# A change to a kernel

A Trainium2 kernel in raw Bass. Each change is traced through the code before it is run; then its result is given, and at the end why.

## The inputs

From the reference program:

~~~python
D_MODEL = 1024
BATCH = 1
SEQ = 512
DEPTH = 2
CHUNK = 64
Q_BLOCK = 128
N_HEADS = 8
QK_NOPE_DIM = 128
QK_ROPE_DIM = 64
V_HEAD_DIM = 128
Q_LORA_RANK = 512
KV_LORA_RANK = 256
ROPE_THETA = 10000.0
MAX_POS_OFFSET = 16384
CONV_WIDTH = 3
D_FF = ((8 * D_MODEL // 3 + 255) // 256) * 256
RMS_EPS = 1e-6
N_MLA_LAYERS = (DEPTH + 1) // 2
N_CONV_LAYERS = DEPTH // 2
MLA_IN_DIM = Q_LORA_RANK + KV_LORA_RANK + QK_ROPE_DIM
kernel_name = "hybrid_mla_shortconv_swiglu_trunk"
_drawn_inputs = setup_inputs
def setup_inputs(seed: int = 0) -> dict:
    key = jax.random.key(seed)
    ks = jax.random.split(key, 24)
    def w(k, shape, fan_in):
        return jax.random.normal(k, shape, jnp.float32) * (fan_in ** -0.5)
    def gain(k, shape):
        return 1.0 + 0.05 * jax.random.normal(k, shape, jnp.float32)
    x = jax.random.normal(ks[0], (BATCH, SEQ, D_MODEL), jnp.float32)
    offset = jax.random.randint(ks[1], (BATCH, 1), 0, MAX_POS_OFFSET, dtype=jnp.int32)
    positions = (offset + jnp.arange(SEQ, dtype=jnp.int32)[None, :]).astype(jnp.int32)
    L_a, L_b = N_MLA_LAYERS, N_CONV_LAYERS
    return {
        "x": x,
        "positions": positions,
        "mla_norm": gain(ks[2], (L_a, D_MODEL)),
        "mla_w_in": w(ks[3], (L_a, D_MODEL, MLA_IN_DIM), D_MODEL),
        "mla_g_cq": gain(ks[4], (L_a, Q_LORA_RANK)),
        "mla_g_ckv": gain(ks[5], (L_a, KV_LORA_RANK)),
        "mla_w_uq": w(ks[6], (L_a, Q_LORA_RANK, N_HEADS * (QK_NOPE_DIM + QK_ROPE_DIM)), Q_LORA_RANK),
        "mla_w_ukv": w(ks[7], (L_a, KV_LORA_RANK, N_HEADS * (QK_NOPE_DIM + V_HEAD_DIM)), KV_LORA_RANK),
        "mla_w_o": w(ks[8], (L_a, N_HEADS * V_HEAD_DIM, D_MODEL), N_HEADS * V_HEAD_DIM),
        "conv_norm": gain(ks[9], (L_b, D_MODEL)),
        "conv_w_in": w(ks[10], (L_b, D_MODEL, 3 * D_MODEL), D_MODEL),
        "conv_w": w(ks[11], (L_b, CONV_WIDTH, D_MODEL), CONV_WIDTH),
        "conv_w_out": w(ks[12], (L_b, D_MODEL, D_MODEL), D_MODEL),
        "ffn_norm": gain(ks[13], (DEPTH, D_MODEL)),
        "ffn_w_gate": w(ks[14], (DEPTH, D_MODEL, D_FF), D_MODEL),
        "ffn_w_up": w(ks[15], (DEPTH, D_MODEL, D_FF), D_MODEL),
        "ffn_w_down": w(ks[16], (DEPTH, D_FF, D_MODEL), D_FF),
        "final_norm": gain(ks[17], (D_MODEL,)),
    }
def setup_inputs(seed=0):
    import zlib
    import numpy as np
    out = dict(_drawn_inputs(seed))
    spreads = {}
    factors = {'mla_norm': 3.256,
     'mla_g_cq': 5.611,
     'mla_g_ckv': 3.639,
     'ffn_norm': 3.196,
     'conv_norm': 4.398}
    for name, (base, spread) in spreads.items():
        noise = np.random.default_rng([zlib.crc32(name.encode()), seed]).standard_normal(out[name].shape)
        drawn = base * np.exp(spread * noise) if base else spread * noise
        out[name] = __import__('jax').numpy.asarray(drawn.astype(out[name].dtype))
    for name, factor in factors.items():
        out[name] = (out[name] * factor).astype(out[name].dtype)
    return out
~~~

## The kernel

This version passes the check below. Parts that the changes do not touch are left out, as marked.

~~~python
from collections import Counter
from contextlib import ExitStack, contextmanager
import math
import numpy as np
import concourse.bass as bass
from concourse import mybir
F32 = mybir.dt.float32
F32R = mybir.dt.float32r
I32 = mybir.dt.int32
ALU = mybir.AluOpType
ACT = mybir.ActivationFunctionType
AX_X = mybir.AxisListType.X
ds = bass.ds
P = 128
SEQ = 512
TOK = SEQ // P
D = 1024
KD = D // P
HEADS, NOPE, ROPE, VDIM = 8, 128, 64, 128
QRANK, KVRANK = 512, 256
KQ, KKV = QRANK // P, KVRANK // P
# ... lines 22 to 25 left out
SCALE = 1.0 / math.sqrt(NOPE + ROPE)
HALF = ROPE // 2
SLOT = KD * 2 * P
PAIRS = HEADS // 2
DOWN_K = [range(0, 8), range(8, 16), range(16, KF)]
UQ_N = KQ * 2 * (NOPE + ROPE)
UKV_N = KKV * 2 * (NOPE + VDIM)
DOWN_N = [len(ks) * 2 * P for ks in DOWN_K]
DOWN_AHEAD = (DOWN_N * 3)[2:8]
VEC_ROWS = [("mla_norm", KD), ("mla_g_cq", KQ), ("mla_g_ckv", KKV), ("ffn_norm0", KD), ("conv_norm", KD),
            ("ffn_norm1", KD), ("final_norm", KD), ("conv_w", CONV * KD)]
VEC = {}
for _name, _rows in VEC_ROWS:
    VEC[_name] = sum(r for _, r in VEC_ROWS[:len(VEC)])
N_VEC = sum(r for _, r in VEC_ROWS)
FREQ, SIGN, HALF_PI, HEAD_MASK = N_VEC, N_VEC + 1, N_VEC + 2, N_VEC + 3
N_COLS = N_VEC + 5
PT_STEP = 3 * P
QN, QR = 0, 2 * SEQ
# ... lines 45 to 53 stand in the diff
BLOCK = K_PAIRS * P
X_B11, X_B12, X_B21, X_B22, X_T1, X_T2, X_T3, X_T4, X_FORMS = range(9)
X_PAIR = X_FORMS * HT
TILE_BYTES = SEQ * 4
PHASE = 256
PLACE = 32
SUMS_AT = [0, 6 * TILE_BYTES]
FORMS_AT = 12 * TILE_BYTES + PLACE
INNER_AT = FORMS_AT + 2 * K_PAIRS * X_PAIR * 4
INNER_HI_AT = PLACE
HELD = 5
MIXER_IN_AT = 2 * MID_TILES * TILE_BYTES + PLACE
MID_AT = [i * MID_TILES * TILE_BYTES + PLACE for i in range(2)]
# ... lines 67 to 73 stand in the diff
FIRST_K = ((0, 1), (1, 2), (2, 3), (3, 5), (5, KD))
FIRST_N = 3 * P
FIRST_PIECES = [(int(k0 >= 5), (k0 - 5 * (k0 >= 5)) * FIRST_N, (k1 - 5 * (k0 >= 5)) * FIRST_N) for k0, k1 in FIRST_K]
WARM_UP = 13
MASKED = -float(2.0 ** 93)
Q_BANKS, K_BANKS, V_BANKS, TURNED, HEAD_BANKS = (4, 5, 6), (1, 2), (4, 5), ((7, 0, 7, 0), (7, 0, 6, 0)), (3, 7)
LATENT_BANKS, KEY_BANK, CQ_BANKS = (4, 5), 6, (1, 2, 0, 3)
W_O_BANKS, DOWN_BANKS, CONV_OUT_BANKS = ((4, 5), (2, 6)), ((4, 5), (6, 7)), ((0, 1), (2, 3))
GATE_BANK, UP_BANK = 4, 0
LEFT_BANKS, HALF_BANKS = (4, 5, 7, 6), (7, 3)
ROUND_USES = dict(b0=6, b1=3, b2=3, b3=3, b4=2, b5=2, b6=2, b7=4)
# ... lines 85 to 93 left out
class Tally:
    def __init__(self):
        self.base, self.here, self.per, self.i = Counter(), Counter(), {}, None
    def add(self, name, k=1):
        self.here[name] += k
        return self.now(name)
# ... lines 100 to 104 left out
    def loop(self, engine, rounds, **per):
        self.base, self.here = self.base + self.here, Counter()
        with engine.Fori(0, rounds) as i:
            self.per, self.i = per, i
            yield i
            assert dict(+self.here) == per, (dict(self.here), per)
        self.base += Counter({k: v * rounds for k, v in per.items()})
        self.here, self.per, self.i = Counter(), {}, None
# ... lines 113 to 115 left out
def turned_view(t, h, qi):
    c0 = PT[h] + qi * P
    return t[:, c0:c0 + TOK * PT_STEP].rearrange("p (j c) -> p j c", j=TOK)[:, 0:qi + 1, 0:P]
def build(nc, x, head_in, positions, weights_in, out):
    with ExitStack() as ctx:
        def sb(name, cols, dt=F32):
            return ctx.enter_context(nc.sbuf_tensor(name, [P, cols], dt))
        def sem(name):
            return ctx.enter_context(nc.semaphore(name))
# ... lines 125 to 131 left out
        def placed(name, at, cols, dt=F32R):
            return nc.alloc_sbuf_tensor_at(name, [P, cols], dt, offset=arena_at + at)
        a_hi, a_lo = (placed(n, MIXER_IN_AT + i * KD * TILE_BYTES, KD * SEQ) for i, n in enumerate(("a_hi", "a_lo")))
        mid_hi, mid_lo = (placed(n, at, MID_TILES * SEQ) for n, at in zip(("mid_hi", "mid_lo"), MID_AT))
        oo_hi, oo_lo = (placed(n, at, HEADS * SEQ) for n, at in zip(("oo_hi", "oo_lo"), HEAD_OUT_AT))
        u_hi, u_lo = (placed(n, at, KD * SEQ) for n, at in zip(("u_hi", "u_lo"), CONV_AT))
        inner, inner_lo = placed("inner", INNER_AT, KF * SEQ, F32), placed("inner_lo", INNER_AT, KF * SEQ)
        inner_hi = placed("inner_hi", INNER_HI_AT, KF * SEQ)
        x_hi, x_lo = (placed(n, FORMS_AT + i * K_PAIRS * X_PAIR * 4, K_PAIRS * X_PAIR) for i, n in enumerate(("x_hi", "x_lo")))
        s_hi, s_lo = ([placed(f"{n}{s}", SUMS_AT[s] + i * 3 * BLOCK * 4, 3 * BLOCK) for s in range(2)]
                      for i, n in enumerate(("s_hi", "s_lo")))
        x_form = [placed(f"x_form{i}", SUMS_AT[i], X_PAIR, F32) for i in range(2)]
        conv_form = [placed(f"conv_form{i}", INNER_AT + i * X_PAIR * 4, X_PAIR, F32) for i in range(2)]
# ... lines 145 to 150 stand in the diff
        block_hi, block_lo = ([t[:, i * SLOT:(i + 1) * SLOT] for t in split_slots] for i in range(2))
        w_hi, w_lo = ([t[:, PLACE // 4 + i * SLOT:PLACE // 4 + (i + 1) * SLOT] for t in split_slots] for i in range(2))
        work = sb("work", 6 * SEQ)
        cos = sb("cos", SEQ)
        rstd = sb("rstd", SEQ)
        acc = sb("acc", SEQ)
        ident, ones = sb("ident", P), sb("ones", P)
        row_max, exp_bias, row_sum, row_inv = (placed(n, SOFTMAX_AT + 32 * i, 8, F32)
                                               for i, n in enumerate(("row_max", "exp_bias", "row_sum", "row_inv")))
# ... lines 160 to 162 left out
        bank = [ctx.enter_context(nc.psum_tensor(f"bank{b}", [P, SEQ], F32)) for b in range(8)]
        A, MID, HEAD_OUT = (a_hi, a_lo), (mid_hi, mid_lo), (oo_hi, oo_lo)
        CONV_IN, INNER, X = (u_hi, u_lo), (inner_hi, inner_lo), (x_hi, x_lo)
        TAIL_FORMS = list(zip(tail_hi, tail_lo))
        LATENT = tuple(t[:, CKV:CKV + KKV * SEQ] for t in HEAD_OUT)
        def tile(t, m, n=SEQ):
            return t[:, m * SEQ:m * SEQ + n]
        x_tokens = [work[:, j % 3 * D:(j % 3 + 1) * D] for j in range(TOK)]
        query_squares = [acc[:, :], sq[:, :], work[:, 3 * SEQ:4 * SEQ], work[:, 4 * SEQ:5 * SEQ]]
# ... lines 172 to 177 left out
            return t[:, h * HT:(h + 1) * HT]
        def y_half(j, half):
            return xT[:, j * D + half * SEQ:j * D + (half + 1) * SEQ]
        sums = work[:, 0:3 * BLOCK]
        rstd2 = tile(work, 3)
        mix_b, mix_y, mix_u = ([tile(mix, w + b) for b in range(2)] for w in (0, 2, 4))
        copies = [[t[:, g * HT:(g + 1) * HT] for t in (work[:, 5 * SEQ:6 * SEQ], acc, cos)] for g in range(2)]
        def gate_half(m, half):
            return work[:, (3 + m) * SEQ + half * HT:(3 + m) * SEQ + (half + 1) * HT]
# ... lines 187 to 192 stand in the diff
            return bank[TURNED[h][qi]][:, 0:(qi + 1) * P].rearrange("p (j c) -> p j c", c=P)
        x_loaded = [sem(f"x_loaded{i}") for i in range(len(FIRST_K))]
        positions_loaded = sem("positions_loaded")
        operands_half_read = sem("operands_half_read")
        raw_loaded = [sem(f"raw_loaded{s}") for s in range(2)]
        piece_loaded = [sem(f"piece_loaded{i}") for i in range(len(FIRST_PIECES))]
        piece_hi = sem("piece_hi")
        piece_split = [sem(f"piece_split{i}") for i in range(len(FIRST_PIECES))]
        tokens_loaded = [sem(f"tokens_loaded{j}") for j in range(TOK)]
# ... lines 202 to 212 left out
        query_squares_added = sem("query_squares_added")
        squares_added = sem("squares_added")
        stat_summed = sem("stat_summed")
        key_rotated = sem("key_rotated")
        key_rest, key_ready = sem("key_rest"), sem("key_ready")
        rotated = sem("rotated")
        token_scales = sem("token_scales")
        tile_summed = sem("tile_summed")
        rms_spread = sem("rms_spread")
# ... lines 222 to 228 stand in the diff
        max_ready = sem("max_ready")
        rotary_done = sem("rotary_done")
        first_query_done = sem("first_query_done")
        inverse_ready = sem("inverse_ready")
        probs_ready = sem("probs_ready")
        probs_turned = sem("probs_turned")
        head_done = sem("head_done")
        weighted = sem("weighted")
        half_summed, half_squared = sem("half_summed"), sem("half_squared")
# ... lines 238 to 254 left out
        def _(sp):
            T = Tally()
            def load_x(i):
                cols = slice(N_COLS + FIRST_K[i][0] * SEQ if i else 0, N_COLS + FIRST_K[i][1] * SEQ)
# ... lines 259 to 263 left out
            def loads(c0, rounds, sizes):
                per = len(sizes)
                with T.loop(sp, rounds, slot0=per // 2, slot1=per // 2) as i:
# ... lines 267 to 275 left out
            T.add("slot0")
            T.add("slot1")
# ... lines 278 to 284 left out
            c = loads(6, PAIRS - 1, [UQ_N, UKV_N])
# ... lines 286 to 295 left out
            for half, ready in ((1, right_ready), (0, left_ready)):
                sp.wait_ge(ready, TOK)
                sp.dma_start(out[(TOK - 1) * P:, half * SEQ:(half + 1) * SEQ], y_half(TOK - 1, half)).then_inc(out_stored, 16)
            sp.wait_ge(out_stored, 16 * (TOK + 1))
        @block.gpsimd
        def _(pool):
# ... lines 302 to 308 left out
            do(pool.memset(ident[:, :], 0.0))
            pool.affine_select(out=ident[:, :], in_=ident[:, :], compare_op=ALU.not_equal, fill=1.0, base=0,
                               pattern=[[-1, P]], channel_multiplier=1).then_inc(ident_made, 1)
            def add_query_squares(m):
                pool.wait_ge(squared, m + 1)
                if m > 1:
                    pool.wait_ge(query_squares_added, m - 1)
                pool.tensor_tensor(acc[:, :], acc[:, :], query_squares[m], ALU.add).then_inc(query_squares_added, 1)
            add_query_squares(1)
            key, turned_key, part = tile(work, 0), tile(work, 1), tile(work, 2)
            pool.wait_ge(trig_done, 3)
            pool.wait_ge(drained[KEY_BANK], 1)
            do(pool.tensor_tensor(turned_key, key, cos[:, :], ALU.mult))
# ... lines 322 to 327 stand in the diff
            def split(s, n=SLOT):
                pool.wait_ge(hi_split[s], T.add(f"slot{s}") - 1)
                pool.tensor_tensor(w_lo[s][:, 0:n], raw[s][:, 0:n], w_hi[s][:, 0:n], ALU.subtract).then_inc(w_split[s], 1)
            T = Tally()
            T.add("slot0", 3)
            T.add("slot1", 3)
            split(0, UQ_N)
            T.add("rope")
            with T.loop(pool, PAIRS - 1, slot0=1, slot1=1, rope=1):
                split(1, UKV_N)
                pool.wait_ge(rope_ready, T.add("rope"))
# ... lines 339 to 341 left out
        def _(pe):
# ... lines 343 to 347 left out
            def product(o, lhs, rhs, start, stop):
                pe.matmul(o, lhs[0], rhs[0], start=start, stop=False, skip_group_check=True)
                pe.matmul(o, lhs[0], rhs[1], start=False, stop=False, skip_group_check=True)
                return pe.matmul(o, lhs[1], rhs[0], start=False, stop=stop, skip_group_check=True)
# ... lines 352 to 374 left out
            def stat(b, tiles):
# ... lines 376 to 378 left out
                pe.matmul(bank[b][:, :], ones[:, :], acc[:, :], start=True, stop=True).then_inc(stat_summed, 1)
            def token_stat(b, squares):
                open_bank(b)
                for j in range(TOK):
                    mm = pe.matmul(bank[b][:, j:j + 1], squares[:, j * P:(j + 1) * P], ones[:, 0:1], start=True, stop=True)
                mm.then_inc(stat_summed, 1)
            def spread(b, diagonals):
                open_bank(b)
                for j in range(TOK):
                    pe.wait_ge(token_scales, T.add("scales"))
                    mm = pe.matmul(bank[b][:, j * P:(j + 1) * P], ones[:, :], diagonals[:, j * P:(j + 1) * P], start=True, stop=True)
                mm.then_inc(rms_spread, 1)
            pe.wait_ge(ones_made, 1)
            for _ in range(WARM_UP):
                pe.matmul(bank[7][:, 0:P], ones[:, :], ones[:, :], start=True, stop=True)
            T.add("slot0")
            T.add("slot1")
# ... lines 396 to 404 left out
            pe.wait_ge(w_split[0], T.add("slot0"))
# ... lines 406 to 414 left out
            pe.wait_ge(w_split[1], T.add("slot1"))
# ... lines 416 to 421 left out
            def key(s, h):
                b = K_BANKS[h]
                open_bank(b)
                for k in range(KKV):
                    mm = product(bank[b][:, :], slot(s, (k * 4 + h) * P), operand(LATENT, k), k == 0, k == KKV - 1)
# ... lines 427 to 429 left out
            def query(s, m, latents=None):
                b = Q_BANKS[m]
                open_bank(b)
                for k in range(KQ):
                    if latents is not None:
                        pe.wait_ge(drained[latents[k][0]], latents[k][1])
                    mm = product(bank[b][:, :], slot(s, (k * 3 + m) * P), operand(A, k), k == 0, k == KQ - 1)
# ... lines 437 to 442 left out
            def values(s):
                for j in range(TOK):
                    b = V_BANKS[j // 2]
                    if j % 2 == 0:
                        open_bank(b)
                    for k in range(KKV):
                        c = tuple(t[:, k * SEQ + j * P:k * SEQ + (j + 1) * P] for t in LATENT)
                        wv = tuple(t[:, (k * 4 + 2) * P:(k * 4 + 4) * P] for t in (w_hi[s], w_lo[s]))
                        mm = product(bank[b][:, j % 2 * 2 * VDIM:(j % 2 + 1) * 2 * VDIM], c, wv, k == 0, k == KKV - 1)
                mm.then_inc(chunk_done[s], 1)
            def scores():
# ... lines 454 to 459 stand in the diff
                    for qi in range(TOK):
                        L = (qi + 1) * P
# ... lines 462 to 473 stand in the diff
                    b = TURNED[h][qi]
                    open_bank(b)
                    for j in range(qi + 1):
                        p0 = PROB[h][qi] + j * P
                        tr = pe.transpose(bank[b][:, j * P:(j + 1) * P], work[:, p0:p0 + P], ident[:, :])
                    tr.then_inc(probs_turned, 1)
                return [(TURNED[h][qi], T.now(f"b{TURNED[h][qi]}")) for qi in tiles]
            def heads(turned, values_taken):
                for b, n in values_taken:
                    pe.wait_ge(drained[b], n)
                for h, o in enumerate(HEAD_BANKS):
# ... lines 485 to 487 left out
                    for j in range(TOK):
                        v0, p0, n = VV + (j * 2 + h) * VDIM, PT[h] + j * SEQ, SEQ - j * P
                        mm = product(bank[o][:, j * P:], tuple(t[:, v0:v0 + VDIM] for t in MID),
                                     tuple(t[:, p0:p0 + n] for t in MID), j == 0, j == TOK - 1)
                    mm.then_inc(head_done, 1)
            pe.wait_ge(w_split[0], T.add("slot0"))
            query(0, 2, query_latents)
            query(0, 0)
            query(0, 1)
            pe.wait_ge(w_split[1], T.add("slot1"))
            pe.wait_ge(operand_ready, made + KKV)
            made += KKV
            key(1, 0)
            key(1, 1)
            values(1)
# ... lines 503 to 511 stand in the diff
                query(0, 2)
                turn(0, (0, 1))
                query(0, 0)
                turned0 = turn(0, (2, 3))
                query(0, 1)
                turned1 = turn(1, (0, 1))
                pe.wait_ge(w_split[1], T.add("slot1"))
                key(1, 0)
                turned1 += turn(1, (2, 3))
                key(1, 1)
# ... lines 522 to 532 left out
            early, half = range(HEADS - 2), (HEADS - 2) // 2
            pe.wait_ge(w_split[0], T.add("slot0"))
# ... lines 535 to 538 left out
            pe.wait_ge(w_split[1], T.add("slot1"))
            output(1, 0, early[:half])
            turned1 = turn(1, (0, 1))
            output(1, 0, early[half:])
            turned1 += turn(1, (2, 3))
            heads((turned0, turned1), values_taken)
            output(1, 1, early[:half])
# ... lines 546 to 550 left out
            output(1, 1, early[half:])
# ... lines 552 to 584 left out
            def last_pair(c):
# ... lines 586 to 592 left out
                def half(h, n, k):
                    return product(bank[HALF_BANKS[h]][:, 0:HT], slot(s, (n * 2 + 1) * P),
                                   tuple(half_of(t, h) for t in operand(INNER, k)), k == 0, k == KF - 1)
                if c < 5:
                    for n, k in enumerate(ks):
                        whole(n, k)
                        half(0, n, k)
                        mm = half(1, n, k)
# ... lines 601 to 605 left out
                for h in range(2):
                    for n, k in enumerate(ks):
                        mm = half(h, n, k)
                    mm.then_inc((half_summed, chunk_done[s])[h], 1)
            def ffn(made, last=False):
# ... lines 611 to 614 left out
                with T.loop(pe, KF // 2 - 1, slot0=1, slot1=1, sums0=1, sums1=1, copied=6,
# ... lines 616 to 637 left out
                else:
                    with T.loop(pe, 2, slot0=3, slot1=3, b4=1, b5=1, b6=1, b7=1):
# ... lines 640 to 663 left out
            def token_sums(h):
                pe.wait_ge(half_squared, h + 1)
                for j in range(2 * h, 2 * h + 2):
                    for squares, first in ((acc, True), (tile(work, 5), False)):
                        mm = pe.matmul(bank[6][:, j:j + 1], squares[:, j * P:(j + 1) * P], ones[:, 0:1], start=first, stop=not first,
                                       skip_group_check=True)
                mm.then_inc(stat_summed, 1)
            def turn_right(h):
                for j in range(2 * h, 2 * h + 2):
                    open_bank(j)
                for m in range(KD // 2, KD):
                    pe.wait_ge(weighted, m + 1 + (h if m == KD - 1 else 0))
                    for j in range(2 * h, 2 * h + 2):
                        c = (m - KD // 2) * P
                        tr = pe.transpose(bank[j][:, c:c + P], final_x(m)[:, j * P:(j + 1) * P], ident[:, :])
                        if m == KD - 1:
                            tr.then_inc(right_turned, 1)
            def turn_left(j):
                b = LEFT_BANKS[j]
                open_bank(b)
                for m in range(KD // 2):
                    tr = pe.transpose(bank[b][:, m * P:(m + 1) * P], final_x(m)[:, j * P:(j + 1) * P], ident[:, :])
# ... lines 686 to 698 left out
        def _(act):
            T = Tally()
            def split(s, n=SLOT):
# ... lines 702 to 704 left out
                act.activation(w_hi[s][:, 0:n], raw[s][:, 0:n], ACT.Copy).then_inc(hi_split[s], 1)
# ... lines 706 to 711 left out
            def take(dst, src, scale=1.0):
                act.activation(dst, src, ACT.Copy, scale=scale).then_inc(hi_taken, 1)
# ... lines 714 to 720 left out
            def take_x(ms):
                for m in ms:
# ... lines 723 to 725 left out
                    take(tile(a_hi, m), tile(xT, m), gain("mla_norm", m))
            def first_split(i):
                act.wait_ge(piece_loaded[i], 16)
                act.activation(piece(w_hi, i), piece(raw, i), ACT.Copy).then_inc(piece_hi, 1)
            def idle_sqrt():
                act.activation(act_scratch[:, :], eps[:, :], ACT.Sqrt)
            act.wait_ge(ones_made, 1)
# ... lines 733 to 736 left out
            T.add("slot0")
            T.add("slot1")
# ... lines 739 to 754 left out
            act.activation(sq[:, :], bank[7][:, :], ACT.Copy).then_inc(drained[7], 1)
            act.wait_ge(rms_spread, 2)
            act.activation(rstd[:, :], bank[0][:, :], ACT.Copy).then_inc(drained[0], 1)
# ... lines 758 to 763 left out
            for t, b in enumerate(LATENT_BANKS):
                act.wait_ge(drained[b], T.add(f"b{b}"))
                take(tile(LATENT[0], t), tile(work, KQ + t))
# ... lines 767 to 769 left out
            def query_latents(ms):
                for m in ms:
                    take(tile(a_hi, m), bank[CQ_BANKS[m]][:, :], gain("mla_g_cq", m))
            act.wait_ge(operands_half_read, 1)
            query_latents(range(2))
            act.wait_ge(chunk_done[1], T.now("slot1"))
            query_latents(range(2, KQ))
            act.wait_ge(key_rotated, 1)
            take(tile(a_hi, KQ + KKV), tile(work, 1))
            split(1, UKV_N)
            act.wait_ge(key_rest, 1)
            for h in range(2):
                act.activation(tile(a_lo, KQ + KKV + h), tile(work, 2), ACT.Copy,
                               scale=vec[:, HEAD_MASK + h:HEAD_MASK + h + 1]).then_inc(key_ready, 1)
# ... lines 784 to 787 left out
            def keys():
                act.wait_ge(keys_done, T.add("keys"))
                for h, b in enumerate(K_BANKS):
                    take(tile(mid_hi[:, KN:], h), bank[b][:, :])
            def queries(s):
                for h in range(2):
# ... lines 794 to 797 left out
                    take(tile(mid_hi[:, QN:], h), bank[Q_BANKS[h]][:, :])
            def values(s):
                act.wait_ge(chunk_done[s], T.now(f"slot{s}"))
                for h, b in enumerate(V_BANKS):
                    take(tile(mid_hi[:, VV:], h), bank[b][:, :])
            def exps(h):
                for qi in range(TOK):
                    act.wait_ge(max_ready, T.add("max"))
                    k, L = h * TOK + qi, (qi + 1) * P
                    act.activation(work[:, PROB[h][qi]:PROB[h][qi] + L], bank[qi][:, 0:L], ACT.Exp, bias=exp_bias[:, k:k + 1],
                                   scale=query_scale[:, qi:qi + 1], accum_out=row_sum[:, k:k + 1]).then_inc(drained[qi], 1)
            def normalised(h):
                for qi in range(TOK):
                    act.wait_ge(inverse_ready, T.add("inverse"))
                    k, pr = h * TOK + qi, work[:, PROB[h][qi]:PROB[h][qi] + (qi + 1) * P]
                    act.activation(pr, pr, ACT.Copy, scale=row_inv[:, k:k + 1]).then_inc(probs_ready, 1)
            def turned(h, tiles):
                for qi in tiles:
                    act.wait_ge(probs_turned, T.add("turned"))
                    take(turned_view(mid_hi, h, qi), turned_bank(h, qi))
            def rotary_queries():
# ... lines 819 to 828 stand in the diff
            T.add("stat", 2)
            act.activation(act_scratch[:, :], eps[:, :], ACT.Exp)
            banks_used(dict(b1=1, b2=1, b4=2, b5=2, b6=1))
            with T.loop(act, PAIRS - 1, slot0=1, slot1=1, keys=1, query=1, max=8, inverse=8, turned=8, rotated=1, **ROUND_USES):
                exps(0)
                normalised(0)
                split(1, UKV_N)
                exps(1)
                normalised(1)
                turned(0, range(TOK))
                turned(1, (0, 1))
                queries(0)
                turned(1, (2, 3))
# ... lines 842 to 847 stand in the diff
            normalised(0)
            split(1)
            exps(1)
            normalised(1)
            turned(0, range(TOK))
            turned(1, range(TOK))
            banks_used(dict(b0=6, b1=2, b2=2, b3=3, b6=1, b7=4))
            def conv_scaled(k):
                if k > 1:
                    act.wait_ge(x_split, T.now("x") + k - 1)
                for h in range(2):
                    act.activation(tile(conv_form[k % 2], h), tile(xT, 2 * k + h), ACT.Copy, scale=gain("conv_norm", 2 * k + h)).then_inc(x_scaled, 1)
                T.add("scaled", 2)
            def conv_tail_hi(k):
                act.wait_ge(x_formed, T.add("formed_x"))
                act.activation(tail_hi[k][:, :], conv_form[k % 2][:, 2 * SEQ:X_PAIR], ACT.Copy).then_inc(x_hi_made, 1)
# ... lines 864 to 869 left out
            def residuals(banks, per, sizes, last=False, norm=None, also=None):
                chunks = KD // 2 * per
                for c in range(chunks):
# ... lines 873 to 880 left out
                    if c % per == per - 1:
                        for h, b in enumerate(banks[pair % len(banks)]):
# ... lines 883 to 886 left out
                            square(tile(xT, 2 * pair + h), tile(work, 4 + h), 2)
                    if also:
                        also(c)
            def x_operands(k, banks, norm, split_next):
                buf, half = x_form[k % 2], X_PAIR // 2
                def part_hi(n):
                    cols = slice(k * X_PAIR + n * half, k * X_PAIR + (n + 1) * half)
                    act.activation(x_hi[:, cols], buf[:, n * half:(n + 1) * half], ACT.Copy).then_inc(x_hi_made, 1)
# ... lines 895 to 898 left out
                for h, b in enumerate(banks):
                    act.wait_ge(drained[b], T.add(f"b{b}"))
                    act.activation(tile(buf, h), tile(xT, 2 * k + h), ACT.Copy, scale=gain(norm, 2 * k + h)).then_inc(x_scaled, 1)
                act.wait_ge(x_scaled, T.add("scaled", 2))
                part_hi(0)
                for h in range(2):
                    square(tile(xT, 2 * k + h), tile(work, 4 + h), 2)
# ... lines 906 to 911 left out
            def silu(m):
                act.wait_ge(gate_scaled, T.add("gated"))
                act.activation(tile(work, 3 + m), tile(work, 3 + m), ACT.Silu).then_inc(silu_done, 1)
            def blocks_hi(s):
# ... lines 916 to 918 left out
                act.activation(block_hi[s][:, :], raw[s][:, :], ACT.Copy).then_inc(hi_split[s], 1)
            def sums_hi_of(s):
                act.activation(s_hi[s][:, :], sums, ACT.Copy).then_inc(sums_hi[s], 1)
            def copy(g, n):
                b = (GATE_BANK, UP_BANK)[g] + (n == 5)
                act.wait_ge(product_done[n], T.add(f"p{n}"))
                act.activation(copies[g][(1, 5, 6).index(n)], bank[b][:, 0:HT], ACT.Copy).then_inc(product_copied, 1)
            def copy_last(g, s):
# ... lines 927 to 929 left out
                act.activation(copies[g][0], bank[b][:, 0:HT], ACT.Copy).then_inc(drained[b], 1)
# ... lines 931 to 957 left out
            def ffn(layer):
# ... lines 959 to 963 left out
                for m in range(2):
                    act.activation(tile(work, 3 + m), tile(work, 3 + m), ACT.Silu).then_inc(silu_done, 1)
# ... lines 966 to 969 left out
                with T.loop(act, rest - 2, slot0=1, slot1=1, formed0=1, formed1=1, p1=2, p5=2, p6=2, gated=2, b0=1, b2=1, b4=1, b6=1):
# ... lines 971 to 995 left out
            def taps(m):
                for b in range(2):
                    act.wait_ge(u_made, m + b + 1)
                    act.activation(mix_y[b], mix_u[b], ACT.Copy, scale=tap(CONV - 1, m + b)).then_inc(taps_started, 1)
# ... lines 1000 to 1017 left out
            def half_square(h):
# ... lines 1019 to 1021 left out
                act.activation(half_of(tile(work, 5), h), half_of(tile(xT, KD - 1), h), ACT.Square).then_inc(half_squared, 1)
# ... lines 1023 to 1026 left out
            def right(j):
                act.wait_ge(token_scaled, j // 2 + 1)
                act.wait_ge(right_turned, j + 1)
                act.activation(y_half(j, 1), bank[j][:, :], ACT.Copy, scale=query_scale[:, j:j + 1]).then_inc(right_ready, 1)
# ... lines 1031 to 1039 left out
        def _(v):
# ... lines 1041 to 1064 left out
            def normed(name, ms):
                for m in ms:
                    do(v.tensor_scalar(at(a_hi, m), at(xT, m), gain(name, m), None, ALU.mult))
                settle()
                for m in ms:
                    ready(v.scalar_tensor_tensor(at(a_lo, m), at(xT, m), gain(name, m), at(a_hi, m).bitcast(F32),
                                                 ALU.mult, ALU.subtract))
# ... lines 1072 to 1085 left out
            def scaled(m, b):
                drain(b, v.tensor_tensor(tile(work, m), bank[b][:, :], rstd[:, :], ALU.mult))
# ... lines 1088 to 1091 left out
            def rotate(dst, tmp, src, b=None):
                do(v.tensor_tensor(dst, src, cos[:, :], ALU.mult))
                for to, of in SWAPPED:
                    part = v.tensor_tensor(tmp[to, :], src[of, :], sin[of, :], ALU.mult)
# ... lines 1096 to 1099 left out
                        do(part)
                settle()
                v.tensor_tensor(dst, dst, tmp, ALU.add).then_inc(rotated, 1)
                T.add("rotated")
            def diagonals(dst, scale):
                for j in range(TOK):
                    v.tensor_scalar(dst[:, j * P:(j + 1) * P], ident[:, :], scale[:, j:j + 1], None, ALU.mult).then_inc(token_scales, 1)
            def small(instruction):
                do(instruction)
# ... lines 1109 to 1119 stand in the diff
            def x_rest(ms):
                for m in ms:
                    taken()
                    ready(v.scalar_tensor_tensor(tile(a_lo, m), tile(xT, m), gain("mla_norm", m), tile(a_hi, m).bitcast(F32),
                                                 ALU.mult, ALU.subtract))
            for i, ks in enumerate(FIRST_K):
                first_split(i)
                x_rest(range(*ks))
            T.add("slot0")
            T.add("slot1")
            angle, turns = cos[:, :], sin[:, :]
            def less_turns(unit):
                do(v.tensor_scalar(turns, angle, 1.0 / (2 * math.pi * unit), ROUND, ALU.mult, ALU.add))
# ... lines 1133 to 1135 left out
                for part in two_pi_parts():
                    do(v.scalar_tensor_tensor(angle, turns, -part * unit, angle, ALU.mult, ALU.add))
# ... lines 1138 to 1141 left out
            do(v.tensor_scalar(angle, angle, vec[:, FREQ:FREQ + 1], None, ALU.mult))
            settle()
            split(0)
            v.wait_ge(latent_squared, KKV)
# ... lines 1146 to 1149 left out
            small(v.tensor_tensor(x_scale2[:, :], x_scale[:, :], x_scale[:, :], ALU.mult))
            v.wait_ge(stat_summed, 1)
            drain(7, v.tensor_tensor(latent_sum[:, :], bank[7][:, 0:TOK], x_scale2[:, :], ALU.mult))
            v.wait_ge(rms_done, T.add("rms"))
            small(v.reciprocal(latent_scale[:, :], latent_rms[:, :]))
            small(v.tensor_tensor(latent_scale[:, :], latent_scale[:, :], x_scale[:, :], ALU.mult))
            v.wait_ge(ident_made, 1)
            diagonals(sq, latent_scale)
            diagonals(acc, x_scale)
            split(1)
            less_turns(1.0)
            v.tensor_scalar(angle, angle, PI_BELOW, -PI_BELOW, ALU.min, ALU.max).then_inc(angles_ready, 1)
            v.wait_ge(drained[7], T.add("b7"))
            for t, b in enumerate(LATENT_BANKS):
                drain(b, v.scalar_tensor_tensor(tile(work, KQ + t), bank[b][:, :], gain("mla_g_ckv", t), sq[:, :], ALU.mult, ALU.mult))
            v.wait_ge(drained[0], T.add("b0"))
            scaled(0, KEY_BANK)
            for t in range(KKV):
# ... lines 1168 to 1173 stand in the diff
                                                ALU.mult, ALU.subtract))
            T.add("squared", KQ)
            def keys():
                for h, b in enumerate(K_BANKS):
                    taken()
                    drain(b, lo(tile(mid_lo[:, KN:], h), bank[b][:, :], tile(mid_hi[:, KN:], h)))
            def queries():
                for h in range(2):
                    b = Q_BANKS[h]
                    taken()
                    drain(b, lo(tile(mid_lo[:, QN:], h), bank[b][:, :], tile(mid_hi[:, QN:], h)))
            def rotate_queries():
                v.wait_ge(rotary_done, T.add("rope"))
                rotate(tile(work, 5), sq[:, :], bank[Q_BANKS[2]][:, :], b=Q_BANKS[2])
            def rotary_queries():
# ... lines 1189 to 1191 left out
                do(lo(rest, tile(work, 5), tile(mid_hi[:, QR:], 0)))
                settle()
                for h in range(2):
                    for half in (0, ROPE):
                        own_dims, other = (slice(half + g * HALF, half + (g + 1) * HALF) for g in (h, 1 - h))
                        ins = v.tensor_copy(tile(MID[h][:, QR:], 0)[other, :], rest[own_dims, :])
                ins.then_inc(rope_ready, 1)
            def values():
                for h, b in enumerate(V_BANKS):
                    taken()
                    drain(b, lo(tile(mid_lo[:, VV:], h), bank[b][:, :], tile(mid_hi[:, VV:], h)))
            def row_maxima(h):
                for qi in range(TOK):
                    k, L = h * TOK + qi, (qi + 1) * P
                    v.wait_ge(scores_done, T.add("scores"))
                    do(v.tensor_reduce(row_max[:, k:k + 1], bank[qi][:, 0:L], AX_X, ALU.max))
                    settle()
                    v.tensor_scalar(exp_bias[:, k:k + 1], row_max[:, k:k + 1], query_scale[:, qi:qi + 1], -1.0,
                                    ALU.mult, ALU.mult).then_inc(max_ready, 1)
            def inverse_sums(h):
                for qi in range(TOK):
                    k = h * TOK + qi
                    v.wait_ge(drained[qi], T.add(f"b{qi}"))
                    v.reciprocal(row_inv[:, k:k + 1], row_sum[:, k:k + 1]).then_inc(inverse_ready, 1)
            def turned(h, tiles):
                for qi in tiles:
                    taken()
                    drain(TURNED[h][qi], lo(turned_view(mid_lo, h, qi), turned_bank(h, qi), turned_view(mid_hi, h, qi)))
# ... lines 1220 to 1227 left out
            def key_take():
                taken()
                lo(tile(work, 2), tile(work, 1), tile(a_hi, KQ + KKV)).then_inc(key_rest, 1)
# ... lines 1231 to 1239 left out
            drain(7, v.tensor_tensor(query_sum[:, :], bank[7][:, 0:TOK], x_scale2[:, :], ALU.mult))
# ... lines 1241 to 1243 left out
            small(v.scalar_tensor_tensor(query_scale[:, :], query_scale[:, :], SCALE, x_scale[:, :], ALU.mult, ALU.mult))
            T.add("slot0")
            with T.loop(v, PAIRS - 1, slot0=1, slot1=1, taken=16, step=13, scores=8, heads=2, rope=1, rotated=1, **ROUND_USES) as i:
# ... lines 1247 to 1251 left out
                v.wait_ge(rope_ready, T.now("rope"))
# ... lines 1253 to 1258 left out
                T.add("slot0")
                T.add("slot1")
                heads(i * (2 * SEQ))
                values()
            T.add("slot1")
# ... lines 1264 to 1272 left out
            def add_scaled(b, m):
                t = tile(work, b % 2)
                drain(b, v.tensor_tensor(t, bank[b][:, :], rstd[:, :], ALU.mult))
# ... lines 1276 to 1280 left out
            def next_operands(ms, name):
# ... lines 1282 to 1284 left out
                add_squares([tile(work, 4), tile(work, 5)])
# ... lines 1286 to 1307 left out
            def x_rest_of(k, n):
                half = X_PAIR // 2
                cols, own = slice(k * X_PAIR + n * half, k * X_PAIR + (n + 1) * half), slice(n * half, (n + 1) * half)
                v.wait_ge(x_hi_made, T.add("x"))
                v.tensor_tensor(x_lo[:, cols], x_form[k % 2][:, own], x_hi[:, cols], ALU.subtract).then_inc(x_split, 1)
            def mixer_out(all_banks):
                for c in range(K_PAIRS):
# ... lines 1315 to 1322 left out
                    add_squares([tile(work, 4), tile(work, 5)])
# ... lines 1324 to 1345 left out
            def plain_round():
# ... lines 1347 to 1354 left out
                for b in range(2):
                    v.wait_ge(silu_done, T.add("silu"))
                    drain(2 + b, v.tensor_tensor(tile(inner, b), bank[2 + b][:, :], tile(work, 3 + b), ALU.mult))
                landed(2, 3)
            def gate_times_rms(m, banks):
                landed(*banks)
                t = tile(work, 3 + m)
                v.tensor_tensor(t, t, rstd[:, :], ALU.mult).then_inc(gate_scaled, 1)
# ... lines 1363 to 1378 left out
            def inner_product(f, m, banks):
# ... lines 1380 to 1382 left out
                v.tensor_tensor(t, t, tile(work, 3 + m), ALU.mult).then_inc(inner_ready, 1)
                T.add("inner")
            def winograd_round(f, last=False):
                def up_half(m, half):
                    return inner[:, ds(f * SEQ + (m * SEQ + half * HT), HT)]
# ... lines 1388 to 1420 left out
            def ffn(name):
                plain_round()
                with T.loop(v, KF // 2 - 2, slot0=1, slot1=1, sums0=1, sums1=1, copied=6, p2=2, p3=2, silu=2,
# ... lines 1424 to 1430 left out
                def weigh(ms):
                    for m in ms:
                        v.tensor_scalar(final_x(m), tile(xT, m), gain("final_norm", m), None, ALU.mult).then_inc(weighted, 1)
# ... lines 1434 to 1440 left out
                def down_round(m, last):
                    for c in range(6):
                        if c % 3 == 2:
# ... lines 1444 to 1447 left out
                            if last and pair == 1:
                                added()
                                weigh([ms[0]])
                                add_squares([tile(work, 4)])
# ... lines 1452 to 1471 left out
            def u_half(m, half):
                return mix_u[m][:, half * HT:(half + 1) * HT]
            def corners(s):
# ... lines 1475 to 1480 left out
                for b in range(2):
                    v.tensor_tensor(mix_u[b], mix_u[b], mix_y[b], ALU.mult).then_inc(u_made, 1)
            def conv_mix(m):
                v.wait_ge(u_made, m + 2)
                for b in range(2):
                    v.wait_ge(taps_started, m + b + 1)
                    do(v.scalar_tensor_tensor(mix_y[b][:, 1:], mix_u[b][:, 0:SEQ - 1], tap(CONV - 2, m + b), mix_y[b][:, 1:], ALU.mult, ALU.add))
                settle()
                for b in range(2):
                    do(v.scalar_tensor_tensor(mix_y[b][:, 2:], mix_u[b][:, 0:SEQ - 2], tap(CONV - 3, m + b), mix_y[b][:, 2:], ALU.mult, ALU.add))
                settle()
                for b in range(2):
                    do(v.tensor_tensor(mix_b[b], mix_b[b], mix_y[b], ALU.mult))
# ... lines 1494 to 1496 left out
            def drained_part(tiles, b0, scale):
                for b in range(2):
                    drain(b0 + b, v.tensor_tensor(tiles[b], bank[b0 + b][:, :], scale, ALU.mult))
# ... lines 1500 to 1507 left out
            do(v.tensor_tensor(rstd2, rstd[:, :], rstd[:, :], ALU.mult))
# ... lines 1509 to 1531 left out
            def half_result(h):
                t, x_last = (half_of(tile(buf, m), h) for buf, m in ((work, 1), (xT, KD - 1)))
# ... lines 1534 to 1538 left out
                drain(b, v.tensor_tensor(t, bank[b][:, 0:HT], half_of(rstd, h), ALU.mult))
# ... lines 1540 to 1542 left out
            def half_weighed(h):
                added()
                v.tensor_scalar(half_of(final_x(KD - 1), h), half_of(tile(xT, KD - 1), h), gain("final_norm", KD - 1), None,
                                ALU.mult).then_inc(weighted, 1)
# ... lines 1547 to 1549 left out
            def left(j):
                v.wait_ge(token_scaled, j // 2 + 1)
                v.wait_ge(left_turned, j + 1)
                v.tensor_scalar(y_half(j, 0), bank[LEFT_BANKS[j]][:, :], query_scale[:, j:j + 1], None, ALU.mult).then_inc(left_ready, 1)
# ... lines 1554 to 1568 left out
def weight_stream(w):
# ... lines 1570 to 1573 left out
    first = columns(w_in, span(QRANK) + span(rotary, HALF) * 2 + span(rotary + HALF, HALF) * 2)
# ... lines 1575 to 1580 left out
    queries = [pair(uq, h, ((0, NOPE), (NOPE, HALF), (NOPE + HALF, HALF))) for h in range(0, HEADS, 2)]
# ... lines 1582 to 1601 left out
def kernel(**inputs):
# ... lines 1603 to 1609 left out
    rows = [w["mla_norm"], w["mla_g_cq"], w["mla_g_ckv"], w["ffn_norm"][0:1], w["conv_norm"], w["ffn_norm"][1:2],
            w["final_norm"][None], w["conv_w"][0]]
    freq = np.float32(1) / np.power(10000.0, np.arange(0, ROPE, 2) / ROPE).astype(np.float32)
    constants = np.stack([np.tile(freq, P // HALF), np.repeat([1, -1], P // 2), np.full(P, math.pi / 2),
                          np.tile(np.repeat([1, 0], HALF), 2), np.tile(np.repeat([0, 1], HALF), 2)])
    constants = constants.astype(np.float32)
    vectors = np.concatenate([r.reshape(-1, P) for r in rows] + [constants]).T
# ... lines 1617 to 1628 left out
~~~

## The check

Each version is built for the chip and then run in the instruction-level simulator with its race detector on. The run must end, and the outputs must be finite and agree with the reference within bounds. A version can fail by a data race, a semaphore race, a deadlock, NaN or inf, wrong values, a read of memory that it has not written, or a refusal by the build. The simulator fills memory that was never written with NaN and refuses most reads of bytes that still belong to an earlier tile.

## Change 1, to the kernel above

~~~diff
--- before.py
+++ after.py
@@ -45,9 +45,8 @@
 KN = QR + SEQ
 VV = KN + 2 * SEQ
 PT = [VV + TOK * 2 * VDIM, VV + TOK * 2 * VDIM + TOK * PT_STEP + P]
-MASK_Q = PT[1] + TOK * PT_STEP + P
-MASK_K = MASK_Q + P
-MID_TILES = (MASK_K + P) // SEQ
+MASK_K = PT[0]
+MID_TILES = -(-(PT[1] + TOK * PT_STEP) // SEQ)
 CKV = (HEADS - KKV) * SEQ
 K_PAIRS = KD // 2
 HT = SEQ // 2
@@ -67,7 +66,7 @@
 TAIL_HI_AT, TAIL_LO_AT = ([FORMS_AT + n * TILE_BYTES for n in at] for at in ((10, 14, 2, 6), (12, 0, 4, 8)))
 MIX_AT = INNER_AT + 2 * KD * TILE_BYTES
 CONV_AT = HEAD_OUT_AT = (INNER_AT, INNER_AT + KD * TILE_BYTES)
-SIN_AT, SQ_AT, SOFTMAX_AT = (INNER_AT + (2 * KD + i) * TILE_BYTES for i in range(3))
+SIN_AT, SQ_AT, *SECOND_AT, SOFTMAX_AT = (INNER_AT + (2 * KD + i) * TILE_BYTES for i in range(5))
 ARENA = INNER_AT + KF * TILE_BYTES
 PI_BELOW = 3.1415925
 ROUND = 1.5 * 2.0 ** 23
@@ -145,6 +144,7 @@
         tail_hi, tail_lo = ([placed(f"{n}{k}", at, 2 * SEQ) for k, at in enumerate(ats)]
                             for n, ats in (("tail_hi", TAIL_HI_AT), ("tail_lo", TAIL_LO_AT)))
         mix = placed("mix", MIX_AT, 6 * SEQ, F32)
+        second = [placed(f"second{h}", SECOND_AT[h], SEQ) for h in range(2)]
         sin, sq = placed("sin", SIN_AT, SEQ, F32), placed("sq", SQ_AT, SEQ, F32)
         raw = [sb(f"raw{s}", SLOT) for s in range(2)]
         split_slots = [sb(f"split{s}", 2 * SLOT + (PHASE, PLACE)[s] // 4, F32R) for s in range(2)]
@@ -187,6 +187,7 @@
         def gain(name, m):
             return vec[:, ds(m + VEC[name], 1)] if not isinstance(m, int) else vec[:, VEC[name] + m:VEC[name] + m + 1]
         SWAPPED = ((slice(0, ROPE), slice(ROPE, P)), (slice(ROPE, P), slice(0, ROPE)))
+        OWN, OTHER = ([[slice(half + g * HALF, half + (g + 1) * HALF) for half in (0, ROPE)] for g in order] for order in ((0, 1), (1, 0)))
         def tap(t, m):
             return vec[:, VEC["conv_w"] + t * KD + m:VEC["conv_w"] + t * KD + m + 1]
         def turned_bank(h, qi):
@@ -222,7 +223,9 @@
         rms_done = sem("rms_done")
         silu_done = sem("silu_done")
         angles_ready, trig_done = sem("angles_ready"), sem("trig_done")
-        masks_made, ones_made, ident_made = sem("masks_made"), sem("ones_made"), sem("ident_made")
+        masks_cleared, query_mask, key_mask = sem("masks_cleared"), sem("query_mask"), sem("key_mask")
+        key_masked, second_ready = sem("key_masked"), sem("second_ready")
+        ones_made, ident_made = sem("ones_made"), sem("ident_made")
         keys_done = sem("keys_done")
         rope_ready = sem("rope_ready")
         scores_done = sem("scores_done")
@@ -322,6 +325,12 @@
             for to, of in SWAPPED:
                 do(pool.tensor_tensor(part[to, :], key[of, :], sin[of, :], ALU.mult))
             pool.tensor_tensor(turned_key, turned_key, part, ALU.add).then_inc(key_rotated, 1)
+            pool.wait_ge(key_mask, 2 * TOK)
+            for h in range(2):
+                pool.wait_ge(key_ready, h + 1)
+                rows = OTHER[h][0]
+                pool.tensor_copy(tile(a_lo, KQ + KKV + h)[rows, :], mid_lo[rows, MASK_K:MASK_K + SEQ]).then_inc(key_masked, 1)
+                pool.wait_ge(key_masked, h + 1)
             pool.wait_ge(rope_ready, 1)
             for m in range(2, KQ):
                 add_query_squares(m)
@@ -454,6 +463,7 @@
                 queries = [T.now("b4") - 1, T.now("b5") - 1]
                 keys = [T.now(f"b{b}") for b in K_BANKS]
                 pe.wait_ge(rope_ready, T.add("rope"))
+                pe.wait_ge(second_ready, T.add("second", 4))
                 for h in range(2):
                     pe.wait_ge(drained[Q_BANKS[h]], queries[h])
                     pe.wait_ge(drained[K_BANKS[h]], keys[h])
@@ -462,12 +472,11 @@
                         open_bank(qi)
                         o = bank[qi][:, 0:L]
                         qn = tuple(t[:, QN + h * SEQ + qi * P:QN + h * SEQ + (qi + 1) * P] for t in MID)
-                        qr = MID[h][:, QR + qi * P:QR + (qi + 1) * P]
+                        qr, second_qr = (t[:, qi * P:(qi + 1) * P] for t in (MID[h][:, QR:QR + SEQ], second[h]))
                         product(o, qn, tuple(t[:, KN + h * SEQ:KN + h * SEQ + L] for t in MID), True, False)
-                        for key in (tile(a_hi, KQ + KKV, L), tile(a_lo, KQ + KKV + h, L)):
-                            pe.matmul(o, qr, key, start=False, stop=False, skip_group_check=True)
-                        pe.matmul(bank[qi][:, L - P:L], mid_hi[:, MASK_Q:MASK_Q + P], mid_hi[:, MASK_K:MASK_K + P],
-                                  start=False, stop=True, skip_group_check=True).then_inc(scores_done, 1)
+                        pe.matmul(o, qr, tile(a_hi, KQ + KKV, L), start=False, stop=False, skip_group_check=True)
+                        pe.matmul(o, second_qr, tile(a_lo, KQ + KKV + h, L), start=False, stop=True,
+                                  skip_group_check=True).then_inc(scores_done, 1)
             def turn(h, tiles):
                 for qi in tiles:
                     pe.wait_ge(probs_ready, T.add("probs"))
@@ -503,9 +512,9 @@
             pe.wait_ge(query_squares_added, KQ - 1)
             token_stat(7, acc)
             pe.wait_ge(key_ready, 2)
-            pe.wait_ge(masks_made, 1)
+            pe.wait_ge(key_masked, 2)
             pe.wait_ge(ident_made, 1)
-            with T.loop(pe, PAIRS - 1, slot0=1, slot1=1, rope=1, probs=8, **ROUND_USES):
+            with T.loop(pe, PAIRS - 1, slot0=1, slot1=1, rope=1, second=4, probs=8, **ROUND_USES):
                 values_taken = [(b, T.now(f"b{b}")) for b in V_BANKS]
                 scores()
                 pe.wait_ge(w_split[0], T.add("slot0"))
@@ -819,10 +828,16 @@
                 act.wait_ge(rotated, T.add("rotated"))
                 for h in range(2):
                     take(tile(MID[h][:, QR:], 0), tile(work, 5))
+            def second_queries():
+                for h in range(2):
+                    for rows in OWN[h]:
+                        act.activation(second[h][rows, :], tile(work, 5)[rows, :], ACT.Copy).then_inc(second_ready, 1)
             rotary_queries()
             queries(0)
             keys()
             split(0, UQ_N)
+            act.wait_ge(query_mask, 2 * TOK)
+            second_queries()
             values(1)
             act.wait_ge(drained[7], T.add("b7"))
             act.activation(token_rms[:, :], query_sum[:, :], ACT.Sqrt, bias=eps[:, 0:1], scale=1.0 / QRANK).then_inc(rms_done, 1)
@@ -842,6 +857,7 @@
                 keys()
                 rotary_queries()
                 split(0)
+                second_queries()
                 values(1)
                 banks_used(ROUND_USES)
             exps(0)
@@ -1109,11 +1125,9 @@
                 settle()
             v.memset(eps[:, :], EPS)
             v.memset(ones[:, :], 1.0).then_inc(ones_made, 1)
-            mask_q, mask_k = (mid_hi[:, c:c + P].bitcast(F32) for c in (MASK_Q, MASK_K))
-            v.memset(mask_q[:, 0:P // 2], 1.0)
-            v.memset(mask_q[:, P // 2:P], 0.0)
-            v.memset(mask_k[:, 0:P // 2], 0.0)
-            v.memset(mask_k[:, P // 2:P], MASKED).then_inc(masks_made, 1)
+            mask_k = mid_lo[:, MASK_K:MASK_K + SEQ]
+            for t in (*second, mask_k):
+                v.memset(t[:, :].bitcast(F32), 0.0).then_inc(masks_cleared, 1)
             def first_split(i):
                 v.wait_ge(piece_hi, i + 1)
                 v.tensor_tensor(piece(w_lo, i), piece(raw, i), piece(w_hi, i), ALU.subtract).then_inc(piece_split[i], 1)
@@ -1168,6 +1182,14 @@
                 taken()
                 ready(lo(tile(LATENT[1], t), tile(work, KQ + t), tile(LATENT[0], t)))
             split(0, UQ_N)
+            v.wait_ge(masks_cleared, 3)
+            for h in range(2):
+                rows = OTHER[h][0]
+                for c in range(TOK):
+                    own_row = ident[rows, rows.start + c:rows.start + c + 1]
+                    queries_of, keys_of = (slice(c * P + half * ROPE, c * P + (half + 1) * ROPE) for half in range(2))
+                    v.tensor_scalar(second[h][rows, queries_of], ones[rows, 0:ROPE], own_row, None, ALU.mult).then_inc(query_mask, 1)
+                    v.tensor_scalar(mask_k[rows, keys_of], ones[rows, 0:ROPE], own_row, MASKED, ALU.mult, ALU.mult).then_inc(key_mask, 1)
             for m, b in enumerate(CQ_BANKS):
                 taken()
                 drain(b, v.scalar_tensor_tensor(tile(a_lo, m), bank[b][:, :], gain("mla_g_cq", m), tile(a_hi, m).bitcast(F32),
~~~

### Trace

**Step 1, the hunks.**
- Constants: MASK_K becomes PT[0], MASK_Q goes, MID_TILES is a ceiling.
- Arena: SECOND_AT takes two tiles between SQ_AT and SOFTMAX_AT.
- `second[h]`, F32R, [128, 512], placed there.
- OWN/OTHER row slices.
- Semaphores masks_cleared, query_mask, key_mask, key_masked and second_ready replace masks_made.
- Pool copies mask rows into a_lo tiles 6 and 7.
- PE scores: wait on second_ready; the separate mask matmul is removed and the last matmul uses `second_qr`.
- PE before the loop: key_masked in place of masks_made; the loop tally gains second=4.
- ACT: `second_queries()` in the preamble and the loop.
- Vector: clears, then one-hot mask writes.

**Step 2, sizes.** QR=1024, KN=1536, VV=2560, PT[0]=3584, PT[1]=3584+1536+128=5248. Before, MASK_K=7040 and MID_TILES=7168/512=14. After, PT[1]+1536=6784, and the ceiling over 512 is 14, so MIXER_IN_AT and MID_AT keep their values. Does `turned_view` overrun? Its largest slice ends at 5248+384+1536=7168, exactly 14 tiles.

**Step 3, arena.** D_FF is 2816, so KF=22 (lines 22 to 25, left out, hold KF; the input shapes give 22). From INNER_AT, oo occupies tiles 0..15, sin 16, sq 17, second 18 and 19, softmax 20. The softmax vectors need 128 bytes, inside 22 tiles. mid and a_* lie below INNER_AT: MIXER_IN_AT is 28 tiles plus 32 bytes and ends at 44 tiles plus 32, and INNER_AT is 12+32=44 tiles plus 32. `mix` (tiles 16..21) and `inner` overlap `second`, but they belong to the conv and FFN phases, whose inputs depend on the attention result and hence on the scores. No printed attention buffer shares tiles 18..20.

**Step 4, row geometry.** OWN[0] is rows 0:32 and 64:96; OTHER[0] is 32:64 and 96:128; OWN[1] and OTHER[1] are swapped. This matches HEAD_MASK, `np.repeat([1, 0], HALF)` tiled twice. a_lo tile 6 therefore holds the key remainder in OWN[0] and zero in OTHER[0]. Previously `qr` times a_lo gave own-row query hi times key lo. Now second[h] has query hi in its own rows, the same Copy of `tile(work, 5)` that MID's own rows hold. OTHER[h][1] of second stays zero, and there a_lo is zero too. The rotary sum is preserved.

**Step 5, does the one-hot mask give the right blocks?** For h=0, rows 32:64, c=0: `ident[rows, 32:33]` is one in row 32 only. second columns 0:64 get the one-hot; mask_k columns 64:128 get it times -2^93. For c=3 the row is 35, second columns 384:448, key columns 448:512. Query block 1 (columns 128:256) carries row 33 in its first 64 columns; against keys 0:256, row 33 is nonzero only at 192:256. So the first half of a block is masked from the second half of the same block, as the removed matmul did. For h=1 the rows are 0:32 with ident columns 0..3; same result. The sum was 128 times -2^93; it is now one -2^93, about -1e28. Scaled and exponentiated, that is still zero, and other entries receive only zeros. A power of two survives F32R rounding.

**Step 6, vector ordering.** Three memsets increment masks_cleared to 3; `v.wait_ge(masks_cleared, 3)` orders the overwrite. ident: `v.wait_ge(ident_made, 1)` stands before `diagonals(sq, ...)`. Is `ones`, written by Vector itself, safe to read? The Trainium skill warns that back-to-back Vector instructions do not make a read after write safe. Here `v.wait_ge(stat_summed, 1)` comes earlier, and PE's increment follows its `ones_made` wait, so the memset has completed. ident, ones and the outputs all start on the same 32-row quadrant; a [32,1] pointer scalar with an immediate second scalar has the form already used for exp_bias.

**Step 7, Pool.** key_mask reaches 2*4=8, the waited value. `pool.wait_ge(key_ready, h + 1)` orders each copy after ACT's write of that a_lo tile. Operands are SBUF with equal start partitions. Can the new wait deadlock? Pool's next wait was `rope_ready` 1, which needs ACT's `rotary_queries`, behind ACT's key_ready writes. Pool thus blocks no longer than before, and key_mask comes from earlier Vector work. PE waits key_masked 2 before the loop.

**Step 8, mask_k bytes reused as PT[0].** Preamble writers of mid_lo end at VV+1024=3584 (values), and 3584:4096 is untouched. The first write there is Vector `turned(0, ...)`, behind probs_turned, scores and key_masked 2. Pool's read has landed by then.

**Step 9, ACT and second_ready.** Each `second_queries` makes 2*2=4 increments. Preamble gives 4, three rounds give 12, total 16. Scores runs three times in the loop and once after, waiting 4, 8, 12 and 16; the tally per round is 4. ACT waits `query_mask` 8 first, so own-row writes follow the clears. Deadlock there? Vector issues these after `split(0, UQ_N)` and before the `CQ_BANKS` remainders. ACT arrives after queries and keys that need those remainders, so Vector is already past.

**Step 10, write after read on `second`.** In a round ACT reaches `second_queries` after `exps(1)`, whose eighth max_ready follows the eighth scores_done, attached to the matmul reading second. PE has finished with the old contents.

**Step 11, write after read on work tile 5.** Could work tile 5 be overwritten before ACT's added read? Exps into `work` need scores, which need second_ready. The next `rotate` follows later still. Vector's `rest` is declared in omitted lines 1189 to 1191; the printed lines show it as a separate destination read back by the copies, and its location cannot be settled here.

**Step 12, matmul group.** start=True is on the first of three product matmuls; the new last one covers all L columns with stop=True. Zeros in `second` came through a bitcast memset, as the old masks did; the others are F32R writes. Four more semaphores fit as far as the printed ones show.

**Step 13, weighing.** No fault is found in counts, layout or arithmetic. The riskiest access is the added ACT read of `tile(work, 5)` after MID is taken, closed for the printed writers by `pe.wait_ge(second_ready, T.add("second", 4))`. The mask store in PT[0] is closed by `pe.wait_ge(key_masked, 2)`. The forecast is a pass, with some risk left in omitted lines.

Verdict before the run: it passes the check (chance of passing: 84 in 100).

### Result

The version passed the check. It also gave the right result on a Trainium2 chip.

## Why change 1 passed

A near version failed with a data race:

~~~text
RaceCondition: Serialization hazard (Pool instruction with Q7 core 0 reading SBUF partitions 32-47 then Pool instruction with Q7 core 2 reading SBUF partitions 32-47): the earlier instruction is Pool instruction #14 and engine Pool is only synchronized with Pool instructions through #13 when the current instruction issues; two Q7 cores both reading, or both writing, the same 16 SBUF partitions at the same time can corrupt data and hang the Pool engine (seen on trn2 hardware). Make the Pool engine wait for the earlier instruction's completion before it issues the current one.
Earlier instruction:
[cut]
~~~

From that version to this one:

~~~diff
--- before.py
+++ after.py
@@ -331,4 +331,5 @@
                 rows = OTHER[h][0]
                 pool.tensor_copy(tile(a_lo, KQ + KKV + h)[rows, :], mid_lo[rows, MASK_K:MASK_K + SEQ]).then_inc(key_masked, 1)
+                pool.wait_ge(key_masked, h + 1)
             pool.wait_ge(rope_ready, 1)
             for m in range(2, KQ):
~~~

The likeliest place to break was the Pool engine. For h=0 `rows = OTHER[h][0]` is 32:64, so the copy starts at partition 32 and Q7 core 0 reads partitions 32-47. A later full-width Pool instruction starts at 0, so core 2 reads partitions 32-47.

The near version lacked only `pool.wait_ge(key_masked, h + 1)`. Its message names this reading pattern and says Pool is synchronized only through #13 when the later instruction issues. The pair is likely the h=0 copy (#14) and the add in `add_query_squares(2)`, since the message is cut before it names them. The h=1 copy has rows 0:32, which cores 0 and 1 serve exactly as in a full-width instruction, so it does not fit.

The waits on `key_ready`, `rope_ready` and `squared` are met by other engines and do not show that the copy has finished. `key_masked` is incremented by the copy itself, so the added wait closes the gap.

The rule comes from the message: two cores may not read, or write, the same 16 partitions at once, and Pool must wait for the earlier instruction. The Trainium skill's GPSIMD page supports its basis: consecutive Pool instructions are not a barrier between the cores.

The trace in hindsight. The forecast was right. Step 7 states no falsehood. The deciding place is step 7, which left the real risk open: of the copy's partitions it said only "Operands are SBUF with equal start partitions", and it never compared the copy's start, 32, with the start, 0, of the add that follows. It did not quote `pool.wait_ge(key_masked, h + 1)`. Step 13 used `pe.wait_ge(key_masked, 2)` for the mask store, which orders PE and not Pool, and named the ACT read of `tile(work, 5)` as riskiest.

Recounted and holding: 14 tiles, 8 increments of key_mask, 16 of second_ready, four semaphores net. Step 11 rested on left-out lines for `rest`, and step 12 on unseen semaphores; the pass settles both doubts for the simulator, and the reported correct run covers the result on the chip.

To carry over. When a change adds a Pool instruction on a partition slice that starts above 0, map Q7 cores from that start, compare with Pool instructions of another start, and look for a Pool wait, direct or through another engine, or an explicit drain, that covers the earlier instruction's completion.
